# A change to a kernel

A Trainium2 kernel in raw Bass. Each change is traced through the code before it is run; then its result is given, and at the end why.

## The inputs

From the reference program:

~~~python
D_MODEL = 1024
BATCH = 1
SEQ = 1024
DEPTH = 1
DEC_BATCH = 8
DEC_SEQ = 1
PAST_LEN = 2048
PAGE_SIZE = 128
N_HEADS_NSA = 8
HEAD_DIM = 64
N_KV_HEADS = 2
GQA_GROUP = N_HEADS_NSA // N_KV_HEADS
CMP_BLOCK = 32
CMP_STRIDE = 16
CMP_HIDDEN = 256
SEL_BLOCK = 64
SEL_TOPK = 16
WINDOW = 512
N_BRANCH = 3
HG_HEADS = 4
HG_DK = 128
HG_DV = 128
HG_CHUNK = 32
NSA_WIDTH = N_HEADS_NSA * HEAD_DIM
HG_WIDTH = HG_HEADS * HG_DK
HG_VWIDTH = HG_HEADS * HG_DV
MIX_WIDTH = NSA_WIDTH + HG_VWIDTH
KV_WIDTH = 2 * N_KV_HEADS * HEAD_DIM
IN_SPLITS = (NSA_WIDTH, KV_WIDTH, KV_WIDTH, KV_WIDTH, N_BRANCH * N_HEADS_NSA,
             HG_WIDTH, HG_WIDTH, HG_VWIDTH, HG_VWIDTH)
IN_WIDTH = sum(IN_SPLITS)
D_FF = -(-8 * D_MODEL // (3 * 256)) * 256
D_PLE = 256
SEL_QBLOCK = 64
WIN_QBLOCK = 128
SCALE = HEAD_DIM ** -0.5
NEG_INF = -1e30
FORCED_SCORE = 1e9
EPS = 1e-6
kernel_name = "nsa_hgrn2_parallel_heads_decode_step"
~~~

The reference program's inputs, by name, type and shape:

~~~text
x_prompt: float32 [1, 1024, 1024]
x_sample: float32 [8, 1, 1024]
cache_kv_cmp: float32 [1, 160, 128, 2, 2, 64]
cache_kv_slc: float32 [1, 160, 128, 2, 2, 64]
state_kv_win: float32 [1, 8, 512, 2, 2, 64]
state_hgrn: float32 [1, 8, 4, 128, 128]
page_table: int32 [8, 16]
p_prompt: float32 [1, 1, 1024, 256]
p_sample: float32 [1, 8, 1, 256]
norm_mix: float32 [1, 1024]
w_in: float32 [1, 1024, 3352]
cmp_pos: float32 [1, 2, 32, 64]
cmp_w1: float32 [1, 2, 2048, 256]
cmp_w2: float32 [1, 2, 256, 64]
hg_lb: float32 [2, 512]
norm_nsa_out: float32 [1, 512]
norm_hg_out: float32 [1, 512]
w_out: float32 [1, 1024, 1024]
norm_ffn: float32 [1, 1024]
w_gate_up: float32 [1, 1024, 5632]
w_down: float32 [1, 2816, 1024]
norm_ple: float32 [1, 1024]
w_ple_gate: float32 [1, 1024, 1024]
w_ple_proj: float32 [1, 256, 1024]
norm_final: float32 [1024]
~~~

## The kernel

This version passes the check below. Parts that the changes do not touch are left out, as marked.

~~~python
from contextlib import ExitStack
import concourse.bass as bass
import concourse.mybir as mybir
from concourse.alu_op_type import AluOpType as ALU
import numpy as np
ACT = mybir.ActivationFunctionType
F32 = mybir.dt.float32
I32 = mybir.dt.int32
F32R = mybir.dt.float32r
AX = mybir.AxisListType
P = 128
SEQ, DEC = 1024, 8
T = SEQ + DEC
GROUPS = 3
# ... lines 15 to 32 left out
V_MIX, V_NSA, V_HG, V_FFN, V_PLE, V_FINAL, V_LB, V_EPS = 0, 8, 12, 16, 24, 32, 40, 48
V_HEAD0, V_HEAD1, V_COLS = 49, 50, 51
class Chain:
    def __init__(self, engine, semaphore, count=0):
        self.engine, self.semaphore, self.count = engine, semaphore, count
    def __call__(self, instruction):
        instruction.then_inc(self.semaphore, 1)
        self.count = self.count + 1
# ... lines 41 to 65 left out
def load_and_split(nc, m):
    with ExitStack() as stack:
# ... lines 68 to 95 left out
        def _(act):
# ... lines 97 to 104 left out
            following.make_high(act)
        @block.vector
        def _(dve):
            nc.vector.memset(m.total[:], 0.0).then_inc(added[0], 1)
            for c in range(KC):
# ... lines 110 to 114 left out
                if c % 2 == 0:
                    dve.wait_ge(squared, c + 1)
                    dve.wait_ge(added[0], c // 2 + 1)
                    nc.vector.tensor_tensor(m.total[:], m.total[:], squares[:, 0], ALU.add).then_inc(added[0], 1)
# ... lines 119 to 121 left out
            nc.vector.tensor_tensor(m.total[:], m.total[:], odd_total[:], ALU.add)
# ... lines 123 to 129 left out
class NormFactor:
    def __init__(self, nc, m, sem, name, banks):
        self.nc, self.m, self.banks = nc, m, banks
        self.mean_ready = sem(f"{name}_mean_ready")
        self.root_ready = sem(f"{name}_root_ready")
        self.ready = sem(f"{name}_factor_ready")
    def mean(self, pe):
        for g in range(GROUPS):
            self.nc.tensor.matmul(self.banks[g][:, 0:G], self.m.mean_weights[:], self.m.total[:, cols(g)],
                                  start=True, stop=True).then_inc(self.mean_ready, 1)
    def root(self, act):
        for g in range(GROUPS):
            act.wait_ge(self.mean_ready, g + 1)
            self.nc.scalar.activation(self.m.scale[:, cols(g)], self.banks[g][:, 0:G], ACT.Sqrt,
                                      bias=self.m.vectors[:, V_EPS:V_EPS + 1]).then_inc(self.root_ready, 1)
    def invert(self, dve):
        for g in range(GROUPS):
            dve.wait_ge(self.root_ready, g + 1)
# ... lines 148 to 150 left out
def final_norm(nc, m):
    with ExitStack() as stack:
        sem = phase(nc, stack)
        result = stack.enter_context(nc.sbuf_tensor("result", [P, KC, T], F32))
        factor = NormFactor(nc, m, sem, "final", m.bank[0:3])
# ... lines 156 to 158 left out
        def _(pe):
            factor.mean(pe)
        @block.scalar
        def _(act):
            factor.root(act)
        @block.vector
        def _(dve):
            factor.invert(dve)
# ... lines 167 to 184 left out
class FirstWeights:
# ... lines 186 to 195 left out
    def make_high(self, act):
        n = self.weights.counts[0]
        act.wait_ge(self.arrived[0], 16)
        self.nc.scalar.activation(self.buffers.high[:, 0, 0:n], self.buffers.raw[:, 0, 0:n],
                                  ACT.Copy).then_inc(self.high_ready, 1)
    def make_low(self, dve):
        n = self.weights.counts[0]
        dve.wait_ge(self.high_ready, 1)
        self.nc.vector.tensor_tensor(self.buffers.low[:, 0, 0:n], self.buffers.raw[:, 0, 0:n],
                                     self.buffers.high[:, 0, 0:n].bitcast(F32), ALU.subtract)
class SplitWeights:
    def __init__(self, nc, sem, name, buffers, weights, primed=False, following=None):
        self.nc, self.weights, self.primed, self.following = nc, weights, primed, following
        self.raw, self.high, self.low = buffers.raw, buffers.high, buffers.low
        self.arrived = [sem(f"{name}_arrived{s}") for s in range(2)]
        self.high_ready = [sem(f"{name}_high_ready{s}") for s in range(2)]
        self.ready = [sem(f"{name}_split_ready{s}") for s in range(2)]
        self.done = [sem(f"{name}_product_done{s}") for s in range(2)]
    def load_all(self, sp, turns):
        def load(weights, turn, s):
            sp.dma_start(self.raw[:, s, 0:weights.counts[s]], weights.source(turn, s)).then_inc(self.arrived[s], 16)
        for s in range(2):
            if self.primed:
                sp.sem_inc(self.arrived[s], 16)
            else:
                load(self.weights, 0, s)
        with sp.Fori(1, turns) as i:
            for s in range(2):
                sp.wait_ge(self.ready[s], i)
                load(self.weights, i, s)
        if self.following:
            for s in range(2):
                sp.wait_ge(self.ready[s], turns)
                load(self.following, 0, s)
            sp.wait_ge(self.arrived[1], 16 * (turns + 1))
    def make_high(self, act, turn, s, first=False, last=False):
        if first and self.primed and s == 0:
            act.sem_inc(self.high_ready[s], 1)
            return
        if last and (s == 1 or not self.following):
            return
        n = (self.following if last else self.weights).counts[s]
        act.wait_ge(self.arrived[s], turn * 16 + 16)
        if not first:
            act.wait_ge(self.done[s], turn * GROUPS)
        self.nc.scalar.activation(self.high[:, s, 0:n], self.raw[:, s, 0:n], ACT.Copy).then_inc(self.high_ready[s], 1)
    def make_low(self, dve, turn, s, first=False, last=False):
        if first and self.primed and s == 0:
            dve.sem_inc(self.ready[s], 1)
            return
        if last and (s == 1 or not self.following):
            return
        n = (self.following if last else self.weights).counts[s]
        dve.wait_ge(self.high_ready[s], turn + 1)
        self.nc.vector.tensor_tensor(self.low[:, s, 0:n], self.raw[:, s, 0:n], self.high[:, s, 0:n].bitcast(F32),
                                     ALU.subtract).then_inc(self.ready[s], 1)
    def product(self, out, s, source, g):
        high, low = source
        n = self.weights.counts[s]
        for k in range(n):
            self.nc.tensor.matmul(out, self.high[:, s, k], high[:, k, cols(g)], start=k == 0, stop=False)
            self.nc.tensor.matmul(out, self.high[:, s, k], low[:, k, cols(g)], start=False, stop=False)
            last = self.nc.tensor.matmul(out, self.low[:, s, k], high[:, k, cols(g)], start=False, stop=k == n - 1)
        return last.then_inc(self.done[s], 1)
def turns_but_last(engine, turns, work):
    with engine.Fori(0, turns - 1) as i:
        work(i, False)
    work(turns - 1, True)
def feature_weights(m, first):
    return Weights(lambda i, s: m.dram["w_feature"][i * 2 + (first + s)], (KC, KC))
def project_features(nc, m, name, first, targets, norm=False, decode=False):
    with ExitStack() as stack:
        sem = phase(nc, stack)
        w = SplitWeights(nc, sem, name, m.buffers, feature_weights(m, first), primed=True)
        banks_free = [sem(f"{name}_banks_free{s}") for s in range(2)]
        factor = NormFactor(nc, m, sem, name, (m.bank[6], m.bank[7], m.bank[5]))
        tokens_mean, tokens_root = sem(f"{name}_tokens_mean"), sem(f"{name}_tokens_root")
        tokens_ready = sem(f"{name}_tokens_ready")
        finished = sem(f"{name}_finished")
        recurrence = DecodeRecurrence(nc, m, stack, sem) if decode else None
        block = stack.enter_context(nc.Block())
        turns = 2 * len(targets)
        @block.sync
        def _(sp):
            w.load_all(sp, turns)
        @block.tensor
# ... lines 282 to 298 stand in the diff
                        if decode and g == 0:
                            recurrence.spread(pe, i * 2 + s, s)
                    if decode:
                        recurrence.read(pe, i * 2 + s, s)
            if decode:
# ... lines 304 to 315 stand in the diff
            if decode:
                for b in range(2):
                    recurrence.load(act, b)
            for c in range(4 * len(targets)):
                target, function = targets[c // 4]
                i, s = c // 2, c % 2
                if i + 1 < turns:
                    w.make_high(act, i + 1, s)
                if function is not None:
                    for g in range(GROUPS):
                        act.wait_ge(banks_free[s], (i + 1) * GROUPS + g + 1)
                        nc.scalar.activation(target[:, c % 4, cols(g)], target[:, c % 4, cols(g)],
                                             function).then_inc(finished, 1)
                if decode:
                    recurrence.store(act, c)
                    if 1 <= c < DEC - 1:
                        recurrence.load(act, c + 1)
            if decode:
                recurrence.finish(act)
        @block.vector
        def _(dve):
            for s in range(2):
                dve.sem_inc(banks_free[s], GROUPS)
                w.make_low(dve, 0, s, first=True)
            if norm:
                factor.invert(dve)
                dve.wait_ge(tokens_root, 1)
                nc.vector.reciprocal(m.token_scale[:, 0:8], m.token_scale[:, 0:8])
                nc.vector.reciprocal(m.token_scale[0:DEC, 8:9], m.token_scale[0:DEC, 8:9]).then_inc(tokens_ready, 1)
            if decode:
                recurrence.prepare(dve)
            for c in range(4 * len(targets)):
                target, i, s = targets[c // 4][0], c // 2, c % 2
                if decode:
                    recurrence.stage(dve, c)
                for g in range(GROUPS):
                    dve.wait_ge(w.done[s], i * GROUPS + g + 1)
                    nc.vector.tensor_tensor(target[:, c % 4, cols(g)], m.bank[3 * s + g][:, 0:G], m.scale[:, cols(g)],
                                            ALU.mult).then_inc(banks_free[s], 1)
                    if decode and g == 0:
                        recurrence.update(dve, c)
                if i + 1 < turns:
                    w.make_low(dve, i + 1, s)
def lower_bound(nc, m):
    with ExitStack() as stack:
        sem = phase(nc, stack)
        step_done = sem("lower_step")
        exp_ready = sem("lower_exp")
        block = stack.enter_context(nc.Block())
        a0, a1 = m.vectors[:, V_LB:V_LB + 4], m.vectors[:, V_LB + 4:V_LB + 8]
        lb, rest, top, shifted = m.lower[:, 0:4], m.lower[:, 4:8], m.lower[:, 8:12], m.lower[:, 12:20]
        @block.vector
        def _(dve):
            step = Chain(dve, step_done)
            step(nc.vector.tensor_tensor(top, a0, a1, ALU.max))
            step(nc.vector.tensor_tensor(shifted[:, 0:4], a0, top, ALU.subtract))
            step(nc.vector.tensor_tensor(shifted[:, 4:8], a1, top, ALU.subtract))
            dve.wait_ge(exp_ready, 1)
            step(nc.vector.tensor_tensor(top, shifted[:, 0:4], shifted[:, 4:8], ALU.add))
            step(nc.vector.reciprocal(top, top))
            step(nc.vector.tensor_tensor(lb, shifted[:, 0:4], top, ALU.mult))
            step(nc.vector.tensor_scalar(rest, lb, -1.0, 1.0, ALU.mult, ALU.add))
        @block.scalar
        def _(act):
            act.wait_ge(step_done, 3)
            nc.scalar.activation(shifted, shifted, ACT.Exp).then_inc(exp_ready, 1)
def project_tokens(nc, m, name, groups, keys=(), stores=None):
    with ExitStack() as stack:
        sem = phase(nc, stack)
        raw = stack.enter_context(nc.sbuf_tensor(f"{name}_raw", [P, 2, 512], F32))
        high = stack.enter_context(nc.sbuf_tensor(f"{name}_high", [P, KC, 512], F32R))
        low = stack.enter_context(nc.sbuf_tensor(f"{name}_low", [P, KC, 512], F32R))
        arrived = [sem(f"{name}_arrived{s}") for s in range(2)]
        high_ready = sem(f"{name}_high_ready")
        low_ready = sem(f"{name}_low_ready")
        tile_done = sem(f"{name}_tile_done")
        tile_kept = sem(f"{name}_tile_kept")
        turned = sem(f"{name}_turned")
        keys_kept = sem(f"{name}_keys_kept")
        block = stack.enter_context(nc.Block())
        @block.sync
        def _(sp):
            n = 0
# ... lines 399 to 441 left out
        def _(dve):
# ... lines 443 to 448 left out
            for group, (target, start, width) in enumerate(groups):
                for k in range(KC):
                    make_low(group, k, width)
                for i, (first, count) in enumerate(TILES):
                    dve.wait_ge(tile_done, n + 1)
                    nc.vector.tensor_scalar(target[0:count, i, 0:width], m.bank[n % 6][0:count, 0:width],
                                            m.token_scale[0:count, i:i + 1], None, ALU.mult).then_inc(tile_kept, 1)
# ... lines 456 to 487 left out
def hgrn_prompt(nc, m):
    with ExitStack() as stack:
# ... lines 490 to 535 left out
        def _(act):
# ... lines 537 to 562 left out
            following.make_high(act)
# ... lines 564 to 772 left out
def compress(nc, m, prompt):
    with ExitStack() as stack:
# ... lines 775 to 778 left out
        count = 1 if prompt else DEC
# ... lines 780 to 789 left out
        before = sb("hidden_before", [P, 2, KVH, n_half])
# ... lines 791 to 898 left out
        def _(act):
            act.sem_inc(blocks_kept, 2)
            act.wait_ge(zeroed, 3 if prompt else 1)
            def work(n, slot):
                for u in range(UNITS):
# ... lines 904 to 910 left out
                    nc.scalar.activation(hidden[:, u // 2, u % 2], before[:, u % 2], ACT.Silu,
                                         bias=m.hidden_bias[:, u:u + 1]).then_inc(hidden_ready, 1)
# ... lines 913 to 948 left out
def prompt_attention(nc, m, part, cache):
    with ExitStack() as stack:
# ... lines 951 to 966 left out
        top, bias, total = sb("score_max", [P, 2, 2]), sb("exp_bias", [P, 2, 2]), sb("exp_total", [P, 4, 2])
# ... lines 968 to 1061 left out
        def _(act):
            def copy(to, source):
                return nc.scalar.activation(to, source, ACT.Copy)
            with act.Fori(0, TURNS) as j:
                for n in range(N + 1):
                    if n < N:
# ... lines 1068 to 1071 left out
                        if is_near(n):
                            nc.scalar.activation(probs[:, n % 2, w:w + P], m.pair[n % 2][:, w:w + P], ACT.Exp,
                                                 scale=SCALE, bias=bias[:, n % 2, 1:2],
                                                 accum_out=total[:, n % 4, 1:2])
                        nc.scalar.activation(probs[:, n % 2, 0:w], m.pair[n % 2][:, 0:w], ACT.Exp, scale=SCALE,
                                             bias=bias[:, n % 2, 0:1],
                                             accum_out=total[:, n % 4, 0:1]).then_inc(probs_ready, 1)
# ... lines 1079 to 1099 left out
        def _(dve):
# ... lines 1101 to 1105 left out
            def maximum(j, n):
# ... lines 1107 to 1124 left out
                nc.vector.tensor_scalar(bias[:, n % 2, 0:c], top[:, n % 2, 0:c], -SCALE, None,
# ... lines 1126 to 1131 left out
            def combine(j, n, seen):
# ... lines 1133 to 1136 left out
                nc.vector.reciprocal(coefficient[:, n % 4, 0:c], total[:, n % 4, 0:c]).then_inc(inverse_ready, 1)
# ... lines 1138 to 1183 left out
def decode_scores(nc, m):
    with ExitStack() as stack:
# ... lines 1186 to 1188 left out
        R = ROWS
# ... lines 1190 to 1274 left out
        def _(act):
            act.wait_ge(small_in, 48)
            nc.scalar.activation(gate[:], gate[:], ACT.Sigmoid).then_inc(exp_done, 1)
            for n, scores in enumerate((cmp[:, 0:N_CMP_D], win[:], slc[:])):
                act.wait_ge(bias_ready, n + 1)
                nc.scalar.activation(scores, scores, ACT.Exp, scale=SCALE, bias=small[:, 3 + n:4 + n],
# ... lines 1281 to 1354 left out
def decode_values(nc, m):
    with ExitStack() as stack:
# ... lines 1357 to 1405 left out
        def _(act):
# ... lines 1407 to 1412 left out
            nc.scalar.activation(m.row_sums[:, 0:QT], m.row_sums[:, 0:QT], ACT.Sqrt, scale=1.0 / NSA,
                                 bias=m.vectors[:, V_EPS:V_EPS + 1]).then_inc(rooted, 1)
# ... lines 1415 to 1430 left out
def norm_recurrent(nc, m):
    with ExitStack() as stack:
# ... lines 1433 to 1459 left out
        def _(act):
# ... lines 1461 to 1470 left out
            nc.scalar.activation(sums[:], sums[:], ACT.Sqrt, scale=1.0 / P,
                                 bias=m.vectors[:, V_EPS:V_EPS + 1]).then_inc(rooted, 1)
# ... lines 1473 to 1527 left out
def mix_features(nc, m):
    with ExitStack() as stack:
# ... lines 1530 to 1543 left out
        def _(act):
            nc.scalar.activation(squares[:], m.o_nsa[0:DEC, QT], ACT.Square, accum_out=sums).then_inc(summed, 1)
            act.wait_ge(summed, 1)
            nc.scalar.activation(sums, sums, ACT.Sqrt, scale=1.0 / NSA,
                                 bias=m.vectors[0:DEC, V_EPS:V_EPS + 1]).then_inc(rooted, 1)
# ... lines 1549 to 1594 left out
class NextNorm:
# ... lines 1596 to 1600 left out
    def clear(self, dve):
        self.nc.vector.memset(self.m.total[:], 0.0).then_inc(self.added, 1)
# ... lines 1603 to 1611 left out
    def on_vector(self, dve, c, g):
# ... lines 1613 to 1621 left out
        total = self.m.total[:, cols(g)]
        self.nc.vector.tensor_tensor(total, total, self.squares[:, g], ALU.add).then_inc(self.added, 1)
def add_linear(nc, m, name, weights, source, primed=False, following=None, load=False, norm=None):
    with ExitStack() as stack:
# ... lines 1626 to 1628 left out
        if norm:
            squares = stack.enter_context(nc.sbuf_tensor(f"{name}_squares", [P, GROUPS, G], F32))
            following_norm = NextNorm(nc, m, squares, sem, name, *norm)
# ... lines 1632 to 1647 left out
        def _(act):
            if load:
                act.dma_start(m.h[:], m.dram["x"]).then_inc(residual_in, 16)
            for s in range(2):
                w.make_high(act, 0, s, first=True)
            def work(i, last):
                for s in range(2):
                    w.make_high(act, i + 1, s, last=last)
# ... lines 1656 to 1680 left out
def gated_pair(nc, m, name, weights, sources, turns, function, finish, primed=False, following=None, norm_second=True,
               first_part=True, embedding=False, final=False):
    with ExitStack() as stack:
# ... lines 1684 to 1687 left out
        factor = NormFactor(nc, m, sem, name, (m.bank[6], m.bank[7], m.bank[5]))
# ... lines 1689 to 1705 left out
        def _(pe):
            if first_part:
                factor.mean(pe)
            with pe.Fori(0, turns) as i:
                for s in range(2):
                    pe.wait_ge(w.ready[s], i + 1)
                    if s and first_part:
                        pe.wait_ge(factor.root_ready, GROUPS)
# ... lines 1714 to 1719 left out
        def _(act):
            for s in range(2):
                w.make_high(act, 0, s, first=True)
            if first_part:
                factor.root(act)
# ... lines 1725 to 1727 left out
            def work(i, last):
                w.make_high(act, i + 1, 0, last=last)
# ... lines 1730 to 1736 left out
                w.make_high(act, i + 1, 1, last=last)
# ... lines 1738 to 1743 left out
        def _(dve):
# ... lines 1745 to 1747 left out
            if first_part:
                factor.invert(dve)
# ... lines 1750 to 1792 left out
    first, _ = PARTS[part]
    return Weights(lambda i, s: m.dram["w_gate_up"][i + first, :, s * KC:(s + 1) * KC], (KC, KC))
def down_weights(m, part):
    first, count = PARTS[part]
# ... lines 1797 to 1800 left out
def feed_forward(nc, m):
    def place(tensor):
        return lambda i, g: tensor[:, bass.ds(i, 1), cols(g)].rearrange("p a t -> p (a t)")
    for n, (first, count) in enumerate(PARTS):
        down = down_weights(m, n)
        last = n + 1 == len(PARTS)
# ... lines 1807 to 1809 left out
        add_linear(nc, m, f"down{n}", down, m.xn, primed=True, following=following,
                   norm=(V_PLE, m.normed) if last else None)
# ... lines 1812 to 1816 left out
def layer(nc, d):
    m = Tensors(d)
    with ExitStack() as stack:
# ... lines 1820 to 1822 left out
        m.bank = [psum[:, i * 512:(i + 1) * 512] for i in range(8)]
# ... lines 1824 to 1837 left out
        m.total, m.scale = sb("square_total", [P, T]), sb("token_factor", [P, T])
        with ExitStack() as dense:
            m.normed = tuple(dense.enter_context(nc.sbuf_tensor(f"normed_{part}", [P, KC, T], F32R))
# ... lines 1841 to 1843 left out
            add_linear(nc, m, "out", out_weights(m), m.xn, following=gate_up_weights(m, 0), load=True,
                       norm=(V_FFN, m.normed))
# ... lines 1846 to 1852 left out
def mixers(nc, m, d, start):
    with ExitStack() as stack:
# ... lines 1855 to 1861 left out
        m.total, m.scale = over("x_square_total", [P, T]), over("x_token_factor", [P, T])
        m.token_scale = over("x_token_factor_rows", [P, 9])
# ... lines 1864 to 1866 left out
        with ExitStack() as recurrent:
            m.q_b = recurrent.enter_context(nc.sbuf_tensor("q_b", [P, 4, T], F32))
            m.forget = recurrent.enter_context(nc.sbuf_tensor("forget", [P, 4, T], F32))
            project_features(nc, m, "recurrent", 0, ((m.q_b, ACT.Silu), (m.forget, ACT.Sigmoid)), norm=True)
# ... lines 1871 to 2024 left out
~~~

## The check

Each version is built for the chip and then run in the instruction-level simulator with its race detector on. The run must end, and the outputs must be finite and agree with the reference within bounds. A version can fail by a data race, a semaphore race, a deadlock, NaN or inf, wrong values, a read of memory that it has not written, or a refusal by the build. The simulator fills memory that was never written with NaN and refuses most reads of bytes that still belong to an earlier tile. The race detector takes semaphore waits and drains, with what follows from them, as order. Queue order serves between TensorE's matmuls and transposes, except in the row-tile case below; on another engine it does not order a compute instruction's write after an earlier compute instruction's read, whatever the distance. It also counts as data races, when nothing orders them, two engines on one PSUM bank and 32-partition quadrant, reads included; two matmuls from different row tiles of one tiling mode into one bank and quadrant; and two Pool instructions in which different Q7 cores both read or both write the same 16 partitions, the cores being counted from each operand's start partition. A wait on an engine's compute instruction covers its earlier compute instructions. Most reads of SBUF or PSUM bytes last written under another tensor's name are refused, padding included.

## Change 1, to the kernel above

~~~diff
--- before.py
+++ after.py
@@ -282,17 +282,18 @@
         def _(pe):
             if norm:
                 factor.mean(pe)
-                pe.wait_ge(factor.root_ready, 1)
                 for i, (start, count) in enumerate(TILES):
-                    last = nc.tensor.matmul(m.bank[6][0:count, i:i + 1], m.total[:, start:start + count],
+                    last = nc.tensor.matmul(m.bank[4][0:count, i:i + 1], m.total[:, start:start + count],
                                             m.mean_weights[:, 0:1], start=True, stop=True)
                 last.then_inc(tokens_mean, 1)
-                pe.wait_ge(factor.root_ready, GROUPS)
             if decode:
                 recurrence.add_nothing(pe, first=True)
             with pe.Fori(0, turns) as i:
                 for s in range(2):
                     pe.wait_ge(w.ready[s], i + 1)
+                    if s and norm:
+                        pe.wait_ge(factor.root_ready, GROUPS)
+                        pe.wait_ge(tokens_root, 1)
                     for g in range(GROUPS):
                         pe.wait_ge(banks_free[s], i * GROUPS + (g + 1))
                         w.product(m.bank[3 * s + g][:, 0:G], s, m.xn, g)
@@ -304,12 +305,14 @@
                 recurrence.add_nothing(pe, first=False)
         @block.scalar
         def _(act):
+            for s in range(2):
+                w.make_high(act, 0, s, first=True)
             if norm:
                 factor.root(act)
                 act.wait_ge(tokens_mean, 1)
                 eps = m.vectors[:, V_EPS:V_EPS + 1]
-                nc.scalar.activation(m.token_scale[:, 0:8], m.bank[6][:, 0:8], ACT.Sqrt, bias=eps)
-                nc.scalar.activation(m.token_scale[0:DEC, 8:9], m.bank[6][0:DEC, 8:9], ACT.Sqrt,
+                nc.scalar.activation(m.token_scale[:, 0:8], m.bank[4][:, 0:8], ACT.Sqrt, bias=eps)
+                nc.scalar.activation(m.token_scale[0:DEC, 8:9], m.bank[4][0:DEC, 8:9], ACT.Sqrt,
                                      bias=eps[0:DEC]).then_inc(tokens_root, 1)
             for s in range(2):
                 w.make_high(act, 0, s, first=True)
~~~

### Trace

1. Hunks in order.
 - PE, norm part: `pe.wait_ge(factor.root_ready, 1)` goes; the nine token matmuls move from `m.bank[6]` to `m.bank[4]`; `pe.wait_ge(factor.root_ready, GROUPS)` goes.
 - PE, loop: for `s` = 1 under `norm`, waits on `factor.root_ready` >= 3 and `tokens_root` >= 1 are added after the wait on `w.ready[s]`.
 - ACT: a loop `for s in range(2): w.make_high(act, 0, s, first=True)` is added before `if norm`. The two token activations read `m.bank[4]`. The context lines at the end of the hunk still hold the same `make_high` loop. Touched: `high`, `raw`, `arrived`, `high_ready`.

2. Removed wait `root_ready >= 1` on PE. It ordered the token matmuls into bank 6 after ACT's root read of bank 6, since `factor` holds banks (6, 7, 5). Does bank 4 need such a wait? `factor.mean` writes banks 6, 7 and 5, and `factor.root` reads the same three. Bank 4 is in neither list, so ACT reading bank 6 while PE writes bank 4 is no conflict of bank and quadrant. The ACT reads of bank 4 follow `act.wait_ge(tokens_mean, 1)`, raised by the last token matmul, and matmuls complete in program order. Each token matmul has `start=True` and writes its own column, with no accumulation across matmuls, so clearing the bits of the bank loses no data.

3. Removed wait `root_ready >= GROUPS` on PE. It protected the banks of the product, `m.bank[3 * s + g]`. For `s` = 0 these are banks 0, 1, 2, which no norm step uses. For `s` = 1 they are banks 3, 4, 5. Bank 5 is read by root group 2 and is covered by the new `root_ready >= 3`; bank 4 is read by the token activations and is covered by `tokens_root >= 1`. Both waits stand before the `g` loop at `s` = 1. In trip 0 they block until ACT has finished; in trips 1 and later they hold at once, as neither semaphore is lowered. DVE reads bank 3 + g only after `w.done[1]`, which comes after those matmuls. The bank move closes cleanly.

4. Can the new PE waits form a cycle? ACT's root waits on `mean_ready`, raised by PE before the loop, and the tokens wait on `tokens_mean`, also before the loop. ACT's new first loop waits on `arrived[1] >= 16`, which SP gives at once with `sp.sem_inc(self.arrived[s], 16)` as the weights are primed. No cycle appears there.

5. The new ACT loop. With `primed=True` and `first=True`, the call for `s` = 0 does `act.sem_inc(self.high_ready[s], 1)` and returns. For `s` = 1 it waits on `arrived[1] >= 16`, skips the `done` wait because `first` is set, and runs `activation(self.high[:, 1, 0:8], self.raw[:, 1, 0:8], ACT.Copy)` with an increment of `high_ready[1]`. Is the old loop removed? The hunk counts 12 lines before and 14 after; the two added lines are exactly this loop, and the closing context keeps the old one. Both run, for every call of `project_features`.

6. Values after both: `high_ready[0]` = 2 and `high_ready[1]` = 2 before turn 1. What does the second activation for `s` = 1 meet?
 - DVE starts with `make_low(dve, 0, 1, first=True)`: it waits on `high_ready[1] >= 1`, met by the first activation, then reads `raw[:, 1]` and `high[:, 1]`, writes `low[:, 1]` and raises `ready[1]` to 1.
 - ACT after its first activation does three root activations (waits on `mean_ready` 1, 2, 3), waits on `tokens_mean`, does two token activations, then repeats `make_high` for `s` = 1, waiting only on `arrived[1] >= 16`, already true.
 Does any of those waits order the repeated write of `high[:, 1]` after the DVE read of it? `mean_ready` and `tokens_mean` come from PE before its loop, and PE there waits on nothing from DVE. No edge leads from the DVE subtract to ACT. The write and the read are unordered.

7. The other parties. SP in `load_all` with i = 1 waits on `ready[1] >= 1` and starts the DMA of turn 1 into `raw[:, 1]`; the repeated ACT activation reads `raw[:, 1]`, and nothing orders the DMA after it. PE at `s` = 1 of trip 0 reads `high[:, 1]` after `ready[1] >= 1` and, with norm, `tokens_root >= 1`; the repeated ACT write follows `tokens_root` on ACT and is not awaited. That is a third unordered pair.

8. Later turns. `make_low(dve, 1, s)` waits on `high_ready[s] >= 2`, which the duplicate has already raised. For `s` = 0 the DVE can then read `raw[:, 0]` while the DMA of turn 1 is still landing, and `high[:, 0]` before ACT has rewritten it. This persists by one through all trips; wrong low parts would follow. It makes no hang, as counts run ahead rather than behind.

9. Is a semaphore race the earlier finding? `high_ready` is raised only by ACT, in queue order. The repeated wait `arrived[1] >= 16` can overlap the turn 1 DMA's increments, but the value 16 was already seen by the same engine. Those increments also need the DVE subtract finished and a DMA landed. The repeated activation meets the running DVE subtract sooner: only five small activations separate it from the first copy, whereas the subtract covers 8 x 128 columns of 128 partitions.

10. Weighing. The bank 4 move and its waits hold. The duplicated `make_high` loop rewrites `high[:, 1]` with no order against the DVE read, and reads `raw[:, 1]` with no order against the next load. This is present on every schedule in the first `project_features` call with `norm=True`, and comes ahead of any value comparison. The forecast is a data race.

Verdict before the run: it fails with a data race (chance of passing: 3 in 100).

### Result

The version failed with a data race.

~~~text
RaceCondition: Single-core race (core 0)
READ(features_raw_49) without proper synchronization with prior op WRITE(features_raw_49) that updates recurrent_arrived1 to 32, but this READ only waited on recurrent_arrived1 >= 16. The prior op is SDMA packets on HWDGE queue of SP (qSPDynamicHW) engines 0,1,2,3,4,5,6,7,8,9,10,11,12,13,14,15 (#16 on engine 0).
Prior Instruction I-246 :  SP DMACopy out=[dt.float32@features_raw_49_set+1024:[[2048, 128], [1, 1024]], R64[SP_bcreg0_lo:SP_bcreg0_hi]] in=[dt.float32@in_w_feature_set:R[SP_tmp_244][[1024, 128], [1, 1024]], R64[SP_bcreg0_lo:SP_bcreg0_hi]] queue=qSPDynamicHW mode=Copy oob_is_err=True cce_op=AluOpType.bypass single_packet=False ant_dge_precooked=True  update:S[recurrent_arrived1]+=16
Current Instruction I-450 : ACT Activation wait:S[recurrent_arrived1]>=16 out=[dt.float32r@features_high_50_set+1024:[[2048, 128], [1, 1024]]] in=[dt.float32@features_raw_49_set+1024:[[2048, 128], [1, 1024]], 0, 1, 0] func=ActivationFunctionType.Copy  update:S[recurrent_high_ready1]++1
~~~

## Trying a fix

Step 7 found this pair: `I-246` is SP's turn 1 load into `raw[:, 1]`, raising `recurrent_arrived1` to 32; `I-450` is the repeated `make_high` activation, which waited only for 16. Dropping the later loop keeps the early split the change wanted.

~~~diff
--- before.py
+++ after.py
@@ -315,6 +315,4 @@
                 nc.scalar.activation(m.token_scale[0:DEC, 8:9], m.bank[4][0:DEC, 8:9], ACT.Sqrt,
                                      bias=eps[0:DEC]).then_inc(tokens_root, 1)
-            for s in range(2):
-                w.make_high(act, 0, s, first=True)
             if decode:
                 for b in range(2):
~~~

One `make_high` loop leaves `high_ready[s]` at 1 before turn 1, so `make_low(dve, 1, s)` again waits for the true copy, and SP's load follows `ready[1]`, hence the only activation on `raw[:, 1]`. PE now starts banks 0 to 2 before the roots finish; banks 4 and 5 stay behind `tokens_root` and `root_ready`. The left-out lines of the decode call are the small remaining risk. Chance of passing: 93 in 100.

The patched version passed the check.

The run confirms that one priming loop is enough for the simulator; the patched version was not run on a chip. The patch cures the fault: it removes the repeated copy and the surplus `high_ready` counts, and adds no wait. The early split, the move to bank 4 and the later PE waits all stay, so nothing of the aim is given up. No run tested those hunks one by one. The printed lines show no other place to mend.

## Why change 1 failed

The deciding rule is in the Trainium skill's DMA page: a load's data has landed only when its full 16 increments have arrived. A wait for the count before them gives no order against its writes. Before the change, the chain copy, subtract, `ready`, load put SP's refill after the only first copy.

A chip could be harmed too: `high` could hold turn 1 or mixed bytes beside a `low` of turn 0. No chip run shows it.

The trace in hindsight. Step 5 decided it by finding both loops alive, and step 7 named the reported pair.

Step 9 does not hold in "The repeated activation meets the running DVE subtract sooner". The load needs `ready[1] >= 1`, which the subtract raises on completion, and the message lists that load as prior to the repeated copy. The subtract was therefore finished. The claim rested on a guess at durations, and step 10 ranked the `high[:, 1]` pair first on it.

The `high[:, 1]` pairs of steps 6 and 7 and the early `high_ready` of step 8 follow from the code, but no message shows them; the repair removes all of them. The patched version keeps the move to bank 4 and its new waits, and its pass supports steps 2 to 4 for the simulator.

To carry over. When a change moves a priming step earlier, check that the old copy is gone; if both remain, recount its semaphore and ask whether the repeated read is still ordered before the refill that the first one released, and whether the repeated write is ordered against the readers of its buffer.
